# Order of the output-projection units, their router tails and the weight and expert prefetch around them

A Trainium2 kernel in Tile, reviewed for correctness before it was run.

## The reference

~~~python
import math
import jax, jax.numpy as jnp
from jax import lax
import numpy as np
D_MODEL = 1024
BATCH = 1
SEQ = 1024
DEPTH = 1
N_HEADS_ATTN = 8
HEAD_DIM = 64
D_ATTN = N_HEADS_ATTN * HEAD_DIM
Q_BLOCK = 128
D_SSM = D_MODEL // 2
SSM_GROUP = 16
N_SSM_GROUPS = D_SSM // SSM_GROUP
SSM_STATE = 64
DT_MIN = 1e-3
DT_MAX = 1e-1
N_EXPERT_GROUPS = 4
EXPERTS_PER_GROUP = 8
N_EXPERTS = N_EXPERT_GROUPS * EXPERTS_PER_GROUP
TOP_K = 2
D_EXPERT = D_MODEL // 4
D_IN_PROJ = 3 * D_ATTN + N_HEADS_ATTN + D_SSM + 2 * D_MODEL
EPS = 1e-6
NEG_INF = -1e30
kernel_name = "hybrid_fox_s5_hier_moe_block"
def _rmsnorm(x, g):
    xf = x.astype(jnp.float32)
    y = xf * lax.rsqrt(jnp.mean(xf * xf, axis=-1, keepdims=True) + EPS)
    return (y * g.astype(jnp.float32)).astype(x.dtype)
def _forgetting_attention(q, k, v, f_logit):
    b, s, h, d = q.shape
    n_blk = s // Q_BLOCK
    log_f = jax.nn.log_sigmoid(f_logit.astype(jnp.float32))
    cum = jnp.cumsum(log_f, axis=1).transpose(0, 2, 1)
    qf = q.astype(jnp.float32).transpose(0, 2, 1, 3) * (d ** -0.5)
    kf = k.astype(jnp.float32).transpose(0, 2, 1, 3)
    vf = v.astype(jnp.float32).transpose(0, 2, 1, 3)
    q_blk = qf.reshape(b, h, n_blk, Q_BLOCK, d).transpose(2, 0, 1, 3, 4)
    c_blk = cum.reshape(b, h, n_blk, Q_BLOCK).transpose(2, 0, 1, 3)
    pos = jnp.arange(s, dtype=jnp.int32)
    p_blk = pos.reshape(n_blk, Q_BLOCK)
    def one_block(args):
        qb, cb, pb = args
        logits = jnp.einsum('bhqd,bhkd->bhqk', qb, kf) + cb[..., :, None] - cum[:, :, None, :]
        causal = pos[None, :] <= pb[:, None]
        logits = jnp.where(causal, logits, NEG_INF)
        p = jax.nn.softmax(logits, axis=-1)
        return jnp.einsum('bhqk,bhkd->bhqd', p, vf)
    o = lax.map(one_block, (q_blk, c_blk, p_blk))
    return o.transpose(1, 0, 3, 2, 4).reshape(b, s, h, d).astype(v.dtype)
def _linear_combine(a, b):
    a1, b1 = a
    a2, b2 = b
    return a2 * a1, a2 * b1 + b2
def _s5(u, A_re, A_im, log_dt, B_re, B_im, C_re, C_im, D_skip, w_glu):
    f32 = jnp.float32
    b, s, _ = u.shape
    uf = u.astype(f32).reshape(b, s, N_SSM_GROUPS, SSM_GROUP)
    A = lax.complex(A_re.astype(f32), A_im.astype(f32))
    dt = jnp.exp(log_dt.astype(f32))[:, None]
    A_bar = jnp.exp(A * dt)
    Bm = lax.complex(B_re.astype(f32), B_im.astype(f32))
    B_bar = ((A_bar - 1.0) / A)[..., None] * Bm
    Bu = jnp.einsum('bsgc,gpc->bsgp', uf.astype(jnp.complex64), B_bar)
    A_seq = jnp.broadcast_to(A_bar, Bu.shape)
    _, state = lax.associative_scan(_linear_combine, (A_seq, Bu), axis=1)
    Cm = lax.complex(C_re.astype(f32), C_im.astype(f32))
    y = jnp.real(jnp.einsum('gcp,bsgp->bsgc', Cm, state))
    y = y + D_skip.astype(f32).reshape(N_SSM_GROUPS, SSM_GROUP) * uf
    y = jax.nn.gelu(y.reshape(b, s, D_SSM))
    y = y * jax.nn.sigmoid(y @ w_glu.astype(f32))
    return y.astype(u.dtype)
def _hier_moe(x, w_rg, b_rg, w_re, b_re, w_gate, w_up, w_down):
    f32 = jnp.float32
    b, s, d = x.shape
    t = b * s
    xt = x.reshape(t, d)
    g_prob = jax.nn.softmax((xt @ w_rg).astype(f32) + b_rg.astype(f32), axis=-1)
    g_top, g_sel = lax.top_k(g_prob, 1)
    e_logits = ((xt @ w_re).astype(f32) + b_re.astype(f32)).reshape(t, N_EXPERT_GROUPS, EXPERTS_PER_GROUP)
    idx = jnp.broadcast_to(g_sel[:, :, None], (t, 1, EXPERTS_PER_GROUP))
    e_in = jnp.take_along_axis(e_logits, idx, axis=1)[:, 0]
    e_prob = jax.nn.softmax(e_in, axis=-1)
    e_top, e_idx = lax.top_k(e_prob, TOP_K)
    w = g_top * e_top / jnp.sum(e_top, axis=-1, keepdims=True)
    expert_id = g_sel * EXPERTS_PER_GROUP + e_idx
    combine = jnp.sum(jax.nn.one_hot(expert_id, N_EXPERTS, dtype=f32) * w[..., None], axis=1).astype(x.dtype)
    y = jnp.zeros_like(xt)
    for e in range(N_EXPERTS):
        h = jax.nn.silu(xt @ w_gate[e]) * (xt @ w_up[e])
        y = y + combine[:, e:e + 1] * (h @ w_down[e])
    return y.reshape(b, s, d)
def setup_inputs(seed: int = 0) -> dict:
    key = jax.random.key(seed)
    ks = jax.random.split(key, 32)
    f32 = jnp.float32
    nrm = lambda k, shape, scale: (jax.random.normal(k, shape, f32) * scale)
    L = DEPTH
    x = jax.random.normal(ks[0], (BATCH, SEQ, D_MODEL), f32)
    norm_mix_g = 1.0 + nrm(ks[1], (L, D_MODEL), 0.02)
    w_in = nrm(ks[2], (L, D_MODEL, D_IN_PROJ), D_MODEL ** -0.5)
    b_forget = jnp.broadcast_to(jnp.linspace(1.0, 6.0, N_HEADS_ATTN, dtype=f32), (L, N_HEADS_ATTN)) + nrm(ks[3], (L, N_HEADS_ATTN), 0.1)
    q_norm_g = 1.0 + nrm(ks[4], (L, HEAD_DIM), 0.02)
    k_norm_g = 1.0 + nrm(ks[5], (L, HEAD_DIM), 0.02)
    ssm_A_re = -0.5 + nrm(ks[6], (L, N_SSM_GROUPS, SSM_STATE), 0.01)
    ssm_A_im = jnp.pi * jnp.arange(SSM_STATE, dtype=f32)[None, None, :] + nrm(ks[7], (L, N_SSM_GROUPS, SSM_STATE), 0.01)
    ssm_log_dt = jax.random.uniform(ks[8], (L, N_SSM_GROUPS), f32, math.log(DT_MIN), math.log(DT_MAX))
    ssm_B_re = nrm(ks[9], (L, N_SSM_GROUPS, SSM_STATE, SSM_GROUP), (2 * SSM_GROUP) ** -0.5)
    ssm_B_im = nrm(ks[10], (L, N_SSM_GROUPS, SSM_STATE, SSM_GROUP), (2 * SSM_GROUP) ** -0.5)
    ssm_C_re = nrm(ks[11], (L, N_SSM_GROUPS, SSM_GROUP, SSM_STATE), (2 * SSM_STATE) ** -0.5)
    ssm_C_im = nrm(ks[12], (L, N_SSM_GROUPS, SSM_GROUP, SSM_STATE), (2 * SSM_STATE) ** -0.5)
    ssm_D = nrm(ks[13], (L, D_SSM), 1.0)
    w_glu = nrm(ks[14], (L, D_SSM, D_SSM), D_SSM ** -0.5)
    w_proj_attn = nrm(ks[15], (L, D_ATTN, D_MODEL), D_ATTN ** -0.5)
    w_proj_ssm = nrm(ks[16], (L, D_SSM, D_MODEL), D_SSM ** -0.5)
    w_out = nrm(ks[17], (L, D_MODEL, D_MODEL), D_MODEL ** -0.5)
    norm_ffn_g = 1.0 + nrm(ks[18], (L, D_MODEL), 0.02)
    w_router_group = nrm(ks[19], (L, D_MODEL, N_EXPERT_GROUPS), D_MODEL ** -0.5)
    b_router_group = nrm(ks[20], (L, N_EXPERT_GROUPS), 0.01)
    w_router_expert = nrm(ks[21], (L, D_MODEL, N_EXPERTS), D_MODEL ** -0.5)
    b_router_expert = nrm(ks[22], (L, N_EXPERTS), 0.01)
    w_expert_gate = nrm(ks[23], (L, N_EXPERTS, D_MODEL, D_EXPERT), D_MODEL ** -0.5)
    w_expert_up = nrm(ks[24], (L, N_EXPERTS, D_MODEL, D_EXPERT), D_MODEL ** -0.5)
    w_expert_down = nrm(ks[25], (L, N_EXPERTS, D_EXPERT, D_MODEL), D_EXPERT ** -0.5)
    return {"x": x, "norm_mix_g": norm_mix_g, "w_in": w_in, "b_forget": b_forget,
            "q_norm_g": q_norm_g, "k_norm_g": k_norm_g,
            "ssm_A_re": ssm_A_re, "ssm_A_im": ssm_A_im, "ssm_log_dt": ssm_log_dt,
            "ssm_B_re": ssm_B_re, "ssm_B_im": ssm_B_im, "ssm_C_re": ssm_C_re, "ssm_C_im": ssm_C_im,
            "ssm_D": ssm_D, "w_glu": w_glu, "w_proj_attn": w_proj_attn, "w_proj_ssm": w_proj_ssm,
            "w_out": w_out, "norm_ffn_g": norm_ffn_g,
            "w_router_group": w_router_group, "b_router_group": b_router_group,
            "w_router_expert": w_router_expert, "b_router_expert": b_router_expert,
            "w_expert_gate": w_expert_gate, "w_expert_up": w_expert_up, "w_expert_down": w_expert_down}
def reference(x, norm_mix_g, w_in, b_forget, q_norm_g, k_norm_g,
              ssm_A_re, ssm_A_im, ssm_log_dt, ssm_B_re, ssm_B_im, ssm_C_re, ssm_C_im,
              ssm_D, w_glu, w_proj_attn, w_proj_ssm, w_out, norm_ffn_g,
              w_router_group, b_router_group, w_router_expert, b_router_expert,
              w_expert_gate, w_expert_up, w_expert_down):
    b, s, _ = x.shape
    splits = np.cumsum([D_ATTN, D_ATTN, D_ATTN, N_HEADS_ATTN, D_SSM, D_MODEL]).tolist()
    for l in range(DEPTH):
        h = _rmsnorm(x, norm_mix_g[l])
        z = h @ w_in[l]
        q, k, v, f, u_ssm, g_attn, g_ssm = jnp.split(z, splits, axis=-1)
        q = _rmsnorm(q.reshape(b, s, N_HEADS_ATTN, HEAD_DIM), q_norm_g[l])
        k = _rmsnorm(k.reshape(b, s, N_HEADS_ATTN, HEAD_DIM), k_norm_g[l])
        v = v.reshape(b, s, N_HEADS_ATTN, HEAD_DIM)
        y_attn = _forgetting_attention(q, k, v, f + b_forget[l]).reshape(b, s, D_ATTN)
        y_ssm = _s5(u_ssm, ssm_A_re[l], ssm_A_im[l], ssm_log_dt[l], ssm_B_re[l], ssm_B_im[l],
                    ssm_C_re[l], ssm_C_im[l], ssm_D[l], w_glu[l])
        mixed = (jax.nn.sigmoid(g_attn) * (y_attn @ w_proj_attn[l])
                 + jax.nn.sigmoid(g_ssm) * (y_ssm @ w_proj_ssm[l]))
        x = x + mixed @ w_out[l]
        x = x + _hier_moe(_rmsnorm(x, norm_ffn_g[l]), w_router_group[l], b_router_group[l],
                          w_router_expert[l], b_router_expert[l],
                          w_expert_gate[l], w_expert_up[l], w_expert_down[l])
    return x
_drawn_inputs = setup_inputs
def setup_inputs(seed=0):
    import zlib
    import numpy as np
    out = dict(_drawn_inputs(seed))
    spreads = {}
    factors = {'norm_mix_g': 3.413,
     'q_norm_g': 5.862,
     'k_norm_g': 5.147,
     'ssm_A_re': 64.0,
     'ssm_B_im': 3.099,
     'ssm_C_re': 2.802,
     'ssm_C_im': 3.007,
     'b_router_group': 26.952,
     'b_router_expert': 20.531,
     'norm_ffn_g': 4.53}
    for name, (base, spread) in spreads.items():
        noise = np.random.default_rng([zlib.crc32(name.encode()), seed]).standard_normal(out[name].shape)
        drawn = base * np.exp(spread * noise) if base else spread * noise
        out[name] = __import__('jax').numpy.asarray(drawn.astype(out[name].dtype))
    for name, factor in factors.items():
        out[name] = (out[name] * factor).astype(out[name].dtype)
    return out
~~~

## The kernel before

This version passed the check below.

Parts that the change does not touch are left out, as marked.

~~~python
import itertools
import math
from contextlib import ExitStack
import concourse.bass as bass
import concourse.tile as tile
from concourse import mybir
from concourse.masks import make_identity
from concourse._compat import with_exitstack
F32 = mybir.dt.float32
F32R = mybir.dt.float32r
BF16 = mybir.dt.bfloat16
I32 = mybir.dt.int32
U32 = mybir.dt.uint32
AF = mybir.ActivationFunctionType
ALU = mybir.AluOpType
AX = mybir.AxisListType
P = 128
D = 1024
S = 1024
NT = S // P
KD = D // P
H = 8
DH = 64
G = 32
CG = 16
EPS = 1e-6
NEG = -1e30
MAGIC = 12582912.0
TWO_PI = 2.0 * math.pi
GB = 8
NE = 32
CAP = 96
SLOTS = 26
SLOTS2 = 9
SLOTSR = 9
NBLK = (S + CAP - 1) // CAP
@with_exitstack
def hybrid_block(ctx: ExitStack, tc: tile.TileContext, t, out):
    nc = tc.nc
    def pool(stack, name, bufs=1, side=None, space=None):
# ... lines 41 to 45 left out
        return stack.enter_context(tc.tile_pool(name=name, bufs=bufs, **kw))
    PSUM = bass.MemoryType.PSUM
# ... lines 48 to 50 left out
    def mmtile():
        return psA.tile([P, 512], F32, tag="A", name="psA_t")
    def smtile():
        return psB.tile([P, 512], F32, tag="B", name="psB_t")
# ... lines 55 to 57 left out
    def slot(name, shape=(S,), dt=F32, where=None):
        pl, n = where or (slab, SLOTS)
        return pl.tile([P] + list(shape), dt, tag="s4", name=name, bufs=n)
# ... lines 61 to 76 left out
    def gate_load(g):
        raws = []
        for kh in range(2):
            raw = wu.tile([P, 2, 520], F32, name="raw_u", bufs=4).rearrange("p a b -> p (a b)")[:, 0:S].rearrange(
# ... lines 81 to 84 left out
    def x_load(i):
        x_ = xp.tile([P, D], F32, name="x" if i < 4 else "x2", tag="x" if i < 4 else "uS", bufs=4)
        nc.sync.dma_start(x_, t["x"][i * P:(i + 1) * P, :])
        return x_
    gmix = cp.tile([P, KD], F32, name="gmix")
# ... lines 90 to 92 left out
    for k in range(0, KD, 2):
        raw_u.append(wu.tile([P, 2, 520], F32, name="raw_u", bufs=4))
        nc.sync.dma_start(raw_u[-1], w_in3[:, k:k + 2, 1536:2056])
    xs2 = [x_load(i) for i in range(4, NT)]
    dt = tp.tile([P, G], F32, name="dt")
    nc.sync.dma_start(dt, t["ssm_log_dt"].partition_broadcast(P))
    ap2 = tp.tile([G, 2, 2, 64], F32, name="ap2")
# ... lines 100 to 102 left out
    ident = cp.tile([P, P], F32, name="ident")
    make_identity(nc, ident)
    identb = cp.tile([P, P], BF16, name="identb")
    nc.vector.tensor_copy(identb, ident)
    mhalf = cp.tile([P, 4], F32, name="mhalf")
# ... lines 108 to 120 left out
    def gate_products(m, w, n):
# ... lines 122 to 129 left out
        ge = gev.tile([P, 512], F32, name="ge")
# ... lines 131 to 135 left out
    FL = fp.tile([64, S], F32, name="FL")
    FL, Fa = FL[0:H], FL[32:32 + H]
    halves = [slice(0, 512), slice(512, S)]
    def normalize(xs):
        for x_ in xs:
            junk = xp.tile([P, D], F32, name="junk")
            ss = xp.tile([P, 1], F32, name="ss", bufs=4)
            nc.scalar.activation(junk, x_, AF.Square, accum_out=ss)
            nc.vector.tensor_scalar(ss, ss, 1.0 / D, EPS, op0=ALU.mult, op1=ALU.add)
            rstd = xp.tile([P, 1], F32, name="rstd", bufs=4)
# ... lines 146 to 148 left out
    def turn_x(xs, k, hs):
        ps = smtile()
        for r in range(4):
            nc.tensor.transpose(ps[:, r * P:(r + 1) * P], xs[r][:, k * P:(k + 1) * P], ident)
# ... lines 153 to 171 left out
    def store_u(pu, pf, half):
        hs = halves[half]
        for m in range(4):
            dst = uS[m].rearrange("p t j -> p j t")[:, half * 64:half * 64 + 64, :]
            src = pu[m].rearrange("p (j t) -> p j t", t=8)
            if m % 2:
                nc.vector.tensor_copy(dst, src)
            else:
                nc.scalar.copy(dst, src)
        nc.scalar.copy(Fa[:, hs], pf[32:32 + H, :])
# ... lines 182 to 190 left out
    with tc.issue_after(power.ins):
        tri = cp.tile([P, P], F32, name="tri")
# ... lines 193 to 195 left out
        mask_s = cp.tile([P, 256], BF16, name="mask_s")
# ... lines 197 to 199 left out
        mask_m = cp.tile([P, P], BF16, name="mask_m")
# ... lines 201 to 203 left out
        bfor = cp.tile([H, 1], F32, name="bfor")
        nc.gpsimd.dma_start(bfor, t["b_forget"].rearrange("(p o) -> p o", o=1))
        gk2 = cp.tile([P, 1], F32, name="gk2")
        gqt = cp.tile([P, 1], F32, name="gqt")
# ... lines 208 to 210 left out
    xs = xs2
    pu, pf = [mmtile() for _ in range(4)], smtile()
    with tc.issue_after(first_half.ins), tc.issue_after(first_act.ins):
        normalize(xs)
# ... lines 215 to 217 left out
    def exp_acc(dst, src, shape, name):
        xc = tp.tile(shape, F32, name=name + "_x")
        n = tp.tile(shape, F32, name=name + "_n")
        q = tp.tile(shape, F32, name=name + "_q")
        s = tp.tile(shape, I32, name=name + "_s")
        nc.vector.tensor_scalar(xc, src, -87.0, 88.0, op0=ALU.max, op1=ALU.min)
        nc.vector.tensor_scalar(n, xc, 1.0 / math.log(2.0), MAGIC, op0=ALU.mult, op1=ALU.add)
        nc.vector.tensor_scalar(n, n, -MAGIC, None, op0=ALU.add)
# ... lines 226 to 237 left out
    Are = tp.tile([P, G], F32, name="Are")
    Aim = tp.tile([P, G], F32, name="Aim")
    ps = smtile()
    for a, dst in ((0, Are), (1, Aim)):
        nc.tensor.transpose(ps[:, a * G:(a + 1) * G],
                            ap2[:, a].rearrange("g o p -> g (o p)"), ident[0:G, 0:G])
        nc.vector.tensor_copy(dst, ps[:, a * G:(a + 1) * G])
    E = tp.tile([P, 9, G], F32, name="E")
    nc.vector.memset(E[:, 0, :], 1.0)
    rd = tp.tile([P, G], F32, name="rd")
# ... lines 248 to 251 left out
    ph = tp.tile([P, G], F32, name="ph")
    nc.vector.tensor_tensor(ph, Aim, dt, ALU.mult)
    nc.vector.tensor_scalar(ph, ph, 1.0 / TWO_PI, None, op0=ALU.mult)
    wt = tp.tile([P, G], F32, name="wt")
    wrap(ph, wt)
    nc.vector.tensor_scalar(ph, ph, -1.0, None, op0=ALU.mult)
    phh = sp.tile([P, G], F32, name="phh")
    phl = sp.tile([P, G], F32, name="phl")
# ... lines 260 to 263 left out
    qt = sp.tile([P, 1], F32, name="qt")
    nc.vector.memset(qt[0:64], 0.0)
    nc.vector.memset(qt[64:128], 0.25)
    sgn = sp.tile([P, 1], F32, name="sgn")
    nc.vector.memset(sgn[0:64], TWO_PI)
    nc.vector.memset(sgn[64:128], -TWO_PI)
    sg = sp.tile([P, 1], F32, name="sg")
    nc.vector.memset(sg[0:64], 1.0)
    nc.vector.memset(sg[64:128], -1.0)
    tn = tp.tile([P, 9, G], F32, name="tn")
    t2 = tp.tile([P, 9, G], F32, name="t2")
    t3 = tp.tile([P, 9, G], F32, name="t3")
# ... lines 276 to 280 left out
    U1 = tp.tile([P, 9, G], F32, name="U1")
    U2 = tp.tile([P, 9, G], F32, name="U2")
# ... lines 283 to 290 left out
    Cre = sp.tile([P, G, CG], F32, name="Cre")
    Cim = sp.tile([P, G, CG], F32, name="Cim")
    for nm, dst in (("ssm_C_re", Cre), ("ssm_C_im", Cim)):
        cin = tp.tile([P, 4, 2, 64], F32, name="cin", bufs=2)
        src = t[nm].rearrange("(b a) c p -> (a c) b p", a=8)
        nc.sync.dma_start(cin[:, :, 0, :], src)
        nc.sync.dma_start(cin[:, :, 1, :], src)
        ps = smtile()
        for b in range(4):
            nc.tensor.transpose(ps[:, b * P:(b + 1) * P],
                                cin[:, b].rearrange("q o p -> q (o p)"), ident)
        nc.scalar.copy(dst.rearrange("p g c -> p (g c)"), ps)
    Bre = tp.tile([P, G, CG], F32, name="Bre")
    Bim = tp.tile([P, G, CG], F32, name="Bim")
# ... lines 305 to 307 left out
    Dd = tp.tile([CG, G], F32, name="Dd")
    nc.sync.dma_start(Dd, t["ssm_D"].rearrange("(g c) -> c g", c=CG))
    D16 = sp.tile([CG, G, CG], F32, name="D16")
    nc.vector.tensor_tensor(D16, Dd.unsqueeze(2).to_broadcast([CG, G, CG]),
                            ident[0:CG, 0:CG].unsqueeze(1).to_broadcast([CG, G, CG]), ALU.mult)
    sc = [tp.tile([P, G], F32, name=f"sc{a}") for a in range(6)]
# ... lines 314 to 331 left out
    Bbr = sp.tile([P, G, CG], F32, name="Bbr")
    Bbi = sp.tile([P, G, CG], F32, name="Bbi")
    bt = tp.tile([P, G, CG], F32, name="bt")
# ... lines 335 to 342 left out
    Bst = sp.tile([P, G, CG], F32, name="Bst")
    nc.vector.tensor_copy(Bst[0:64], Bbr[0:64])
    nc.vector.tensor_copy(Bst[64:128], Bbi[64:128])
    U1r = sp.tile([P, G, 8], F32, name="U1r")
    U2r = sp.tile([P, G, 8], F32, name="U2r")
    U1g = sp.tile([P, G, 9], F32, name="U1g")
    U2g = sp.tile([P, G, 9], F32, name="U2g")
# ... lines 350 to 353 left out
    E8 = sp.tile([P, G], F32, name="E8")
    nc.vector.tensor_copy(E8, E[:, 8, :])
    j8 = sp.tile([P, P], F32, name="j8")
# ... lines 357 to 361 left out
    uS.extend(xp.tile([P, 8, P], F32, name="uS", tag="uS", bufs=4) for m in range(4))
    store_u(pu, pf, 0)
    pu, pf = [mmtile() for _ in range(4)], smtile()
    raw_gs = [gate_load(g) for g in range(2)]
    gates = {}
    def gate_run(m):
        g = m // 2
        if m % 2 == 0:
            if g + 1 not in gates and g + 1 < 8:
                gates[g + 1] = gate_split(raw_gs[g + 1])
            if g + 2 < 8:
# ... lines 373 to 387 left out
    def forget_sums():
        fl, fa = FL, Fa
        nc.vector.scalar_tensor_tensor(fa, fl, -1.0, fl, op0=ALU.mult, op1=ALU.max)
        nc.scalar.activation(fa, fa, AF.Exp, scale=-1.0)
        nc.scalar.activation(fa, fa, AF.Ln, bias=1.0)
        nc.vector.scalar_tensor_tensor(fl, fl, 0.0, fa, op0=ALU.min, op1=ALU.subtract)
        ones = fs.tile([H, S], F32, name="Fo")
        nc.gpsimd.memset(ones, 1.0)
        nc.gpsimd.dma_start(negF_d[:, 2, :], ones)
        nc.gpsimd.dma_start(negF_d[:, 3, :], ones)
        fm = fs.tile([H, S], F32, name="Fm")
# ... lines 399 to 404 left out
        negFh = fs.tile([H, S], F32R, name="Fh")
# ... lines 406 to 411 left out
    with ExitStack() as st:
# ... lines 413 to 415 left out
        Yg = up.tile([P, 8, 512], F32, name="Yg")
        wp2 = st.enter_context(tc.tile_pool(name="ssm_w", bufs=1, side="right", reuse_waits="tile"))
        uTs = []
        def load_u(b):
            uT = wp2.tile([P, GB, P], F32, name="uT", bufs=3)
# ... lines 421 to 428 left out
        for b in range(G // GB):
# ... lines 430 to 432 left out
            v = wp2.tile([P, GB, P], F32, name="v", tag="t1")
            w = wp2.tile([P, GB, P], F32, name="w", tag="t2")
            CO = wp2.tile([P, GB, P], F32, name="CO")
            SI = wp2.tile([P, GB, P], F32, name="SI")
# ... lines 437 to 446 left out
            HQ = wp2.tile([P, GB, 9, CG], F32, name="HQ")
            PT = wp2.tile([P, GB, 8, CG], F32, name="PT", tag="t4")
            tq = wp2.tile([P, GB, 9, CG], F32, name="tq", tag="t3")
# ... lines 450 to 458 left out
            Mt = wp2.tile([P, GB, P], F32, name="Mt")
            nc.gpsimd.memset(Mt, 0.0)
            Ka = wp2.tile([CG, GB, P], F32, name="Ka")
            for q4 in range(GB // 4):
                ps = smtile()
                for r in range(4):
                    g = q4 * 4 + r
# ... lines 466 to 474 left out
            def turn(dst, src, sl, op):
                zt = wp2.tile([P, 4, P], F32, name="zt", bufs=2)
# ... lines 477 to 481 left out
            zin = wp2.tile([P, GB, P], F32, name="zin")
            uT = uTs[b]
            for q4 in range(GB // 4):
                sl = slice(q4 * 4, q4 * 4 + 4)
                psp = smtile()
                for r in range(4):
                    g = q4 * 4 + r
# ... lines 489 to 491 left out
                Pm = wp2.tile([P, 4, P], F32, name="Pm")
                nc.scalar.copy(Pm, v4(psp))
                px = smtile()
                for r in range(4):
                    nc.tensor.matmul(px[:, r * P:(r + 1) * P], Pm[:, r, :], uT[:, q4 * 4 + r, :],
                                     start=True, stop=True)
                turn(zin[:, sl, :], v4(px), sl, ALU.subtract)
            rho = wp2.tile([P, GB, P], F32, name="rho", tag="t4")
            nc.vector.tensor_copy(rho, E8[:, gs].unsqueeze(2).to_broadcast([P, GB, P]))
            nc.vector.memset(rho[:, :, 0:1], 0.0)
            zc = wp2.tile([P, GB, P], F32, name="zc", tag="t2")
            nc.gpsimd.memset(zc[:, :, 0:1], 0.0)
            for q4 in range(GB // 4):
                sl = slice(q4 * 4, q4 * 4 + 4)
                rs = smtile()
                nc.vector.tensor_tensor_scan(rs, rho[:, sl].rearrange("p g j -> p (g j)"),
                                             zin[:, sl].rearrange("p g j -> p (g j)"),
                                             0.0, op0=ALU.mult, op1=ALU.add)
                turn(zc[:, sl, 1:P], v4(rs)[:, :, 0:P - 1], sl, ALU.add)
                ps = smtile()
                for r in range(4):
                    g = q4 * 4 + r
# ... lines 514 to 526 left out
    with ExitStack() as st:
# ... lines 528 to 536 left out
        yT = gp.tile([P, 4, S], F32, name="yT")
        yTh = gp.tile([P, 4, S], F32R, name="yTh")
        yTl = gp.tile([P, 4, S], F32R, name="yTl")
        for k in range(4):
            for half in range(2):
                ps = smtile()
                for r in range(4):
                    nc.tensor.transpose(ps[:, r * P:(r + 1) * P],
# ... lines 545 to 550 left out
        for m in range(4):
            ms = slice(m * P, m * P + P)
            for n in range(2):
                ns = slice(n * 512, n * 512 + 512)
                ps = smtile()
                for k in range(4):
                    wh, wl = [w_[:, k % 2, ms] for w_ in wgl_[k // 2]]
# ... lines 558 to 560 left out
                sgl = gp.tile([P, 512], F32, name="sgl", bufs=2)
                nc.scalar.activation(sgl, ps, AF.Sigmoid)
                yo = gp.tile([P, 512], F32, name="yo", bufs=2)
# ... lines 564 to 568 left out
    for m in range(12, 16):
        gate_run(m)
    def split_slot(nm, src, cols=slice(0, S), dst=None, where=None):
        raw = slot("yr" + nm, where=where)
        nc.sync.dma_start(raw[:, cols], src)
        yh, yl = dst or (slot("yh" + nm, dt=F32R, where=where), slot("yl" + nm, dt=F32R, where=where))
        nc.scalar.copy(yh[:, cols], raw[:, cols])
        nc.vector.tensor_tensor(yl[:, cols], raw[:, cols], f32(yh[:, cols]), ALU.subtract)
        return yh, yl
    def mixed_weights(a, mg):
        w3 = t["w_proj_attn" if a == 0 else "w_proj_ssm"].rearrange("(k p) f -> p k f", p=P)
        raw = slot("raw_m", (4, 256))
        nc.sync.dma_start(raw, w3[:, :, mg * P:mg * P + 256])
# ... lines 582 to 592 left out
    def mixed_group(ys, mg, wg, emit, grp, pss, by_tokens=False):
        ws, gts = wg
        for n, j in [(n, j) for n in range(2) for j in range(2)] if by_tokens else [(n, j) for j in range(2) for n in range(2)]:
            ns = slice(n * 512, n * 512 + 512)
            ps = pss[2 * j + n] if pss else mmtile()
            for k in grp:
                yh, yl = ys[k]
# ... lines 600 to 611 left out
    def mixed_ssm():
# ... lines 613 to 623 left out
        for mg in range(0, KD, 2):
            wg = wg if mg == 0 else mixed_weights(1, mg)
            yield from mixed_group(ys, mg, wg, emit, (0, 1, 2, 3), None)
    gev_stack.close()
    st = ctx.enter_context(ExitStack())
    ap_ = pool(st, "att", 1, side="right")
    sel = ap_.tile([P, 2, P], F32R, name="sel")
# ... lines 631 to 633 left out
    def run_all(*gens):
        live = [[g, n, lo, hi, 0] for g, n, lo, hi in gens]
        while live:
            x = min(live, key=lambda v: v[2] + (v[4] + 0.5) / v[1] * (v[3] - v[2]))
            try:
                next(x[0])
# ... lines 640 to 644 left out
    def proj_weights(pr):
        parts = []
        for k2 in range(0, KD, 2):
            wh = wq.tile([P, 2, 384], F32R, name="wqh", bufs=5)
            wl = wq.tile([P, 2, 384], F32R, name="wql", bufs=5)
            raw = wq.tile([P, 2, 3, P], F32, name="raw_q", bufs=2)
# ... lines 651 to 658 left out
    def new_pair(pr):
# ... lines 660 to 662 left out
        p_.V = ap_.tile([P, NT, 2, 2, 64], F32R, name="V", bufs=2)
# ... lines 664 to 671 left out
    def proj(p_, half):
        qk = slot("qk", (4, 256))
        ss = ap_.tile([P, 4, 4], F32, name="ss", bufs=2)
        rstd = ap_.tile([P, 4, 4], F32, name="rstd", bufs=2)
# ... lines 676 to 701 left out
    def prep(p_, half):
        qk = p_.qk
        ns = slice(half * 512, half * 512 + 512)
        pk = smtile()
        for r in range(4):
            nc.tensor.transpose(pk[:, r * P:(r + 1) * P], qk[:, r, 128:256], ident)
        pq = smtile()
        for r in range(4):
            nc.tensor.transpose(pq[:, r * P:(r + 1) * P], qk[:, r, 0:128], ident)
        yield
        for a in range(2):
            rows = slice(a * 64, a * 64 + 64)
            kx, ky = p_.KX[a], p_.KY[a]
            qx = ap_.tile([P, 512], F32R, tag="QX", name="QX", bufs=4)
            qy = ap_.tile([P, 512], F32R, tag="QY", name="QY", bufs=4)
# ... lines 717 to 726 left out
        for a in range(2):
            kx, qx = p_.KX[a], p_.QX[a, half]
            mx = ap_.tile([P, 2, 4], F32, name="mx", bufs=2)
            for r in range(4):
                i = half * 4 + r
                qs = slice(r * P, r * P + P)
                for c in range(half + 1):
                    valid = min(512, (i + 1) * P - c * 512)
                    n = max(256, valid)
                    ps = smtile()
                    diag = (c == half)
                    nc.tensor.matmul(ps[:, :n], qx[0:66, qs], kx[0:66, c * 512:c * 512 + n],
                                     start=True, stop=not diag)
                    if diag:
                        nc.tensor.matmul(ps[:, valid - P:valid], identb, mask_m,
                                         start=False, stop=True)
                    nc.vector.tensor_reduce(mx[:, c, r:r + 1], ps[:, :valid], axis=AX.X, op=ALU.max)
                yield
            if half:
                nc.vector.tensor_tensor(mx[:, 0, :], mx[:, 0, :], mx[:, 1, :], ALU.max)
            ps = smtile()
            nc.tensor.transpose(ps[0:4, 0:P], mx[:, 0, :], ident)
            mh = ap_.tile([4, P], F32R, name="mh", bufs=2)
            ml = ap_.tile([4, P], F32R, name="ml", bufs=2)
# ... lines 751 to 755 left out
    def attend(p_, c, last=None):
        nkt = 4 * c + 4
        yu = ap_.tile([P, 512], F32, name="yu", bufs=1)
        sums = []
        for a in range(2):
            kx, qx, ky, qy = p_.KX[a], p_.QX[a, c], p_.KY[a], p_.QY[a, c]
            acc = psA.tile([P, 512], F32, tag="A", name="acc")
            sm = ap_.tile([P, 512], F32, name="sm", bufs=2)
# ... lines 764 to 769 left out
            for kt in range(nkt):
                ks = slice(kt * P, kt * P + P)
                o0 = max(0, kt * P - c * 512)
                diag = kt >= 4 * c
                if 512 - o0 < 256:
                    o0 -= P
                    d0, dn = 0, 256
                else:
                    d0, dn = 128, 128
                n = 512 - o0
                ps = smtile()
                nc.tensor.matmul(ps[:, :n], ky[:, ks], qy[:, o0:], start=True, stop=False)
                if diag:
                    nc.tensor.matmul(ps[:, 0:dn], identb, mask_s[:, d0:d0 + dn], start=False, stop=False)
                nc.tensor.matmul(ps[:, :n], kx[0:68, ks], qx[0:68, o0:], start=False, stop=True)
                pH = ap_.tile([P, 512], F32R, name="pH", bufs=4)
                pL = ap_.tile([P, 512], F32R, tag="pL", name="pL", bufs=4)
                nc.scalar.activation(pH[:, :n], ps[:, :n], AF.Exp)
                pe = ap_.tile([P, 512], F32, name="pe", bufs=3) if kt else sm
# ... lines 789 to 792 left out
                late.append((kt, o0, n, pH, pL))
                if len(late) > 3:
                    values(*late.pop(0))
                yield
# ... lines 797 to 801 left out
            sh = ap_.tile([P, 512], F32R, name="sh", bufs=1)
            nc.scalar.copy(sh, sm)
            sl = ap_.tile([P, 512], F32R, tag="pL", name="sl", bufs=4)
            nc.vector.tensor_tensor(sl, sm, f32(sh), ALU.subtract)
            sums += [(a, sh), (a, sl)]
            yield
        ps = smtile() if last is not None else mmtile()
        for j, (a, v) in enumerate(sums):
            nc.tensor.matmul(ps, sel[:, a], v, start=(j == 0), stop=(j == 3))
# ... lines 811 to 824 left out
    for pr in range(4):
        if pr < 3:
            nxt = new_pair(pr + 1)
            run_all((attend(cur, 0), 10, 0.1, 1), (proj(nxt, 0), 12, 0, 1), (prep(cur, 1), 10, 0.25, 1))
            if pr < 2:
                run_all((attend(cur, 1), 18, 0.1, 1), (proj(nxt, 1), 12, 0, 1), (prep(nxt, 0), 10, 0.3, 1))
            else:
                fill = mixed_ssm()
                run_all((attend(cur, 1), 18, 0.1, 1), (proj(nxt, 1), 12, 0, 0.9), (prep(nxt, 0), 10, 0.3, 1),
                        (itertools.islice(fill, 5), 5, 0.9, 1.1))
            cur = nxt
        else:
            wq_stack.close()
            slab2 = pool(ctx, "slab2")
            S2 = (slab2, SLOTS2)
            y3 = []
            ya, wgs = [], []
            def ready_a():
                for k in range(3):
                    ya.append(split_slot("a", yaT_d[k * P:(k + 1) * P, :], where=S2))
                    yield
                for mg in (0, 2):
# ... lines 847 to 853 left out
    SR = (slabR, SLOTSR)
    S1 = (slab, SLOTS)
    mxw = [SR] * 4 + [S2] + [SR] * 3
    mxh, mxl = {}, {}
    def emit_a(m, ns, ps, gt):
# ... lines 859 to 861 left out
        for q in range(2):
            v = m // 4, 2 * n + q
            if m % 4 == 0:
                mxh[v] = slot("mxh", (4, 256), F32R)
                mxl[v] = slot("mxl", (4, 256), F32R, where=mxw.pop(0))
            mh, ml = mxh[v][:, m % 4], mxl[v][:, m % 4]
            gq = gt[:, q * 256:q * 256 + 256]
            nc.scalar.copy(mh, gq)
            nc.vector.tensor_tensor(ml, gq, f32(mh), ALU.subtract)
    def go(gen):
        for _ in gen:
            pass
    pss = [[mmtile() for _ in range(4)], [smtile() for _ in range(4)]]
    for q in range(2):
        go(mixed_group(ya, 2 * q, wgs[q], emit_a, (0, 1, 2), pss[q]))
    ya.append(split_slot("a", yaT_d[384:512, 0:512], slice(0, 512), y3.pop()))
    wo3 = t["w_out"].rearrange("(k p) f -> p k f", p=P)
    wos, wos_raw = {}, {}
    def out_loads(n):
        for c in range(len(wos_raw), len(wos_raw) + n):
            h, k2 = c // 4, c % 4
            raw = slot("raw_o", (2, 512), where=S2)
            tc.keep_in_program_order(nc.sync.dma_start(raw, wo3[:, 2 * k2:2 * k2 + 2, h * 512:h * 512 + 512]))
            wos_raw[h, k2] = raw
    def out_splits(n):
        for c in range(len(wos), len(wos) + n):
            raw = wos_raw[c // 4, c % 4]
            wh, wl = slot("woh", (2, 512), F32R), slot("wol", (2, 512), F32R)
            nc.scalar.copy(wh, raw)
            nc.vector.tensor_tensor(wl, raw, f32(wh), ALU.subtract)
            wos[c // 4, c % 4] = wh, wl
    def out_weights(n):
        out_loads(n)
        out_splits(n)
    wg = mixed_weights(0, 4)
    for q in range(2):
        go(mixed_group(ya, 2 * q, wgs[q], emit_a, (3,), pss[q]))
        if q == 0:
            wgn = mixed_weights(0, 6)
            out_weights(2)
    go(mixed_group(ya, 4, wg, emit_a, (0, 1, 2, 3), [mmtile() for _ in range(4)]))
    out_weights(3)
    go(mixed_group(ya, 6, wgn, emit_a, (0, 1, 2, 3), None, True))
    out_loads(3)
    rp = pool(ctx, "rout")
    gid = rp.tile([P, 4, 8], F32, name="gid")
    nc.gpsimd.iota(gid, pattern=[[1, 4], [0, 8]], base=0, channel_multiplier=0,
                   allow_small_or_imprecise_dtypes=True)
    gid = gid.rearrange("p a b -> p (a b)")
    trib = rp.tile([P, P], BF16, name="trib")
    nc.vector.tensor_copy(trib, tri)
    oneb = rp.tile([P, P], BF16, name="oneb")
    nc.vector.memset(oneb, 1.0)
    run = rp.tile([P, NE], BF16, name="run")
    nc.vector.memset(run, 0.0)
    iocap = rp.tile([P, CAP], F32, name="iocap")
    nc.gpsimd.iota(iocap, pattern=[[1, CAP]], base=0, channel_multiplier=0,
                   allow_small_or_imprecise_dtypes=True)
    place = rp.tile([P, 2], F32, name="place")
# ... lines 921 to 924 left out
    spot = rp.tile([P, NT, 2], I32, name="spot")
    ent = rp.tile([P, NT, 2, 2], F32, name="ent")
    for a in range(2):
        nc.gpsimd.iota(ent[:, :, a, 0:1], pattern=[[P, NT], [0, 1]], base=0, channel_multiplier=1,
                       allow_small_or_imprecise_dtypes=True)
    xn_d = tc.dram_tile([S, D], F32, name="xn_d")
    tbl_d = tc.dram_tile([NE * CAP * NBLK, 2], F32, name="tbl_d")
    def load_expert(e, raws, wd):
        if isinstance(e, int):
            sel = lambda ap: ap[e]
        else:
            sel = lambda ap: ap[bass.ds(e, 1)].rearrange("o a b -> (o a) b")
        wd3 = sel(t["w_expert_down"]).rearrange("(p j) f -> p j f", j=2)
# ... lines 938 to 980 left out
    ORDER = [(o % 4) * 8 + o // 4 for o in range(NE)]
    def place_of(nm, shape, tiles, c, where):
        def get():
            if c not in tiles:
                tiles[c] = slot(nm, shape, where=where)
            return tiles[c]
        return get
    RAW = [[S2] * 4, [S2] * 4, [S1] * 4, [S1] * 4, [S1, S1, SR, SR]]
    SET = [o % 5 for o in range(NE)]
    WD = [[S1] * 2, [SR] * 2, [SR] * 2, [S1] * 2, [S2, SR]]
    raw_t, wd_t, ws_t = {}, {}, {}
    ahead = [load_expert(ORDER[o], [place_of("raw_e", (4, 256), raw_t, (SET[o], q), RAW[SET[o]][q]) for q in range(4)],
                         [place_of("wd", (S,), wd_t, (o % 5, j), WD[o % 5][j]) for j in range(2)]) for o in range(NE)]
    got = []
    AHEAD = {0: [(0, 6)], 2: [(1, 6)], 8: [(2, 4)], 12: [(3, 6), (4, 2)], 14: [(4, 2)]}
    ix = rp.tile([CAP, NE], I32, name="ix")
    wts = rp.tile([CAP, NE], F32, name="wts")
    empty = rp.tile([P, NE], F32, name="empty")
    cnt = rp.tile([P, NE], F32, name="cnt")
    XG = []
    def rows_tile(where):
        XG.append(slot("XG", where=where) if where is SR else where.tile([P, S], F32, name="XG"))
        nc.gpsimd.memset(XG[-1], 0.0)
    ptab = mmtile()
    with ExitStack() as st:
        xp = pool(st, "x1p", 1, side="right")
        gfB = xp.tile([P, D], F32, name="gfB")
        nc.sync.dma_start(gfB, t["norm_ffn_g"].partition_broadcast(P))
        wrt = xp.tile([P, KD, 40], F32, name="wrt")
        nc.vector.memset(wrt[:, :, 4:8], 0.0)
        nc.sync.dma_start(wrt[:, :, 0:4], t["w_router_group"].rearrange("(k p) f -> p k f", p=P))
        nc.sync.dma_start(wrt[:, :, 8:40], t["w_router_expert"].rearrange("(k p) f -> p k f", p=P))
        gcol = xp.tile([P, KD], F32, name="gcol")
        nc.sync.dma_start(gcol, t["norm_ffn_g"].rearrange("(k p) -> p k", p=P))
        nc.vector.tensor_tensor(wrt, wrt, gcol.unsqueeze(2).to_broadcast([P, KD, 40]), ALU.mult)
        rbias = xp.tile([P, 40], F32, name="rbias")
        nc.vector.memset(rbias[:, 4:8], NEG)
        nc.sync.dma_start(rbias[:, 0:4], t["b_router_group"].partition_broadcast(P))
        nc.sync.dma_start(rbias[:, 8:40], t["b_router_expert"].partition_broadcast(P))
        x1s = {}
        def product(i, n):
            if i not in x1s:
                x1s[i] = slot("x1", where=(SR, S2)[i - NT + 2]) if i >= NT - 2 else xp.tile([P, D], F32, name="x1", bufs=2)
                nc.gpsimd.dma_start(x1s[i], t["x"][i * P:(i + 1) * P, :])
            x1 = x1s[i]
            ns = slice(n * 512, n * 512 + 512)
            ps = mmtile()
            for k in range(KD):
                if k == KD // 2:
                    yield
                mh, ml = [v[k // 4, i // 2][:, k % 4, i % 2 * P:i % 2 * P + P] for v in (mxh, mxl)]
                wh, wl = [v[:, k % 2, :] for v in wos[n, k // 2]]
                nc.tensor.matmul(ps, mh, wh, start=(k == 0), stop=False)
                nc.tensor.matmul(ps, mh, wl, start=False, stop=False)
                nc.tensor.matmul(ps, ml, wh, start=False, stop=(k == KD - 1))
            nc.vector.tensor_tensor(x1[:, ns], ps, x1[:, ns], ALU.add)
        def tail(i):
            order = [n for j, n in units if j == i]
            x1 = x1s[i]
            ts_ = slice(i * P, (i + 1) * P)
            junk = xp.tile([P, 512], F32, name="junk1", bufs=1)
            ss = xp.tile([P, 2], F32, name="ss1", bufs=5)
            apart = i >= NT // 2
            for h in range(2):
                if apart or h == 0:
                    pl = smtile()[:, 0:40]
                n = order[h]
                ps = smtile()
                for r in range(4):
                    k = n * 4 + r
                    nc.tensor.transpose(ps[:, r * P:(r + 1) * P], x1[:, k * P:(k + 1) * P], ident)
                xT = xp.tile([P, 4, P], F32, name="xT1", bufs=2)
                xf = xT.rearrange("p a b -> p (a b)")
                nc.scalar.copy(xf[:, 0:256], ps[:, 0:256])
                nc.vector.tensor_copy(xf[:, 256:512], ps[:, 256:512])
                nc.scalar.activation(junk, x1[:, n * 512:n * 512 + 512], AF.Square, accum_out=ss[:, h:h + 1])
                for r in range(4):
                    k = n * 4 + r
                    nc.tensor.matmul(pl, xT[:, r, :], wrt[:, k, :], start=((apart or h == 0) and r == 0),
                                     stop=((apart or h == 1) and r == 3))
                if h == 0:
                    if apart:
                        first = xp.tile([P, 40], F32, name="first", bufs=4)
                        nc.vector.tensor_copy(first, pl)
                    yield
            if apart:
                nc.vector.tensor_tensor(first, pl, first, ALU.add)
                pl = first
            nc.gpsimd.dma_start(out[ts_, :], x1)
            rstd = xp.tile([P, 1], F32, name="rstd1", bufs=2)
            nc.vector.tensor_tensor(rstd, ss[:, 0:1], ss[:, 1:2], ALU.add)
            nc.vector.tensor_scalar(rstd, rstd, 1.0 / D, EPS, op0=ALU.mult, op1=ALU.add)
            nc.gpsimd.tensor_tensor(rstd, rstd, mhalf[:, 0:1], ALU.pow)
            sm = lambda nm, n=1, dt_=F32: xp.tile([P, n], dt_, name=nm, bufs=2)
            lg = sm("lg", 40)
            nc.vector.scalar_tensor_tensor(lg, pl, rstd, rbias, op0=ALU.mult, op1=ALU.add)
            g8 = lg[:, 0:8]
            gm = sm("gm", 8)
            nc.vector.max(gm, g8)
            gi = xp.tile([P, 8], U32, name="gi")
            nc.vector.max_index(gi, gm, g8)
# ... lines 1082 to 1088 left out
            le = xp.tile([P, 32], F32, name="le")
            nc.vector.tensor_scalar(le, gid, gf, NEG, op0=ALU.not_equal, op1=ALU.mult)
            nc.vector.tensor_tensor(le, le, lg[:, 8:40], ALU.add)
            em = sm("em", 8)
            nc.vector.max(em, le)
            ei = xp.tile([P, 8], U32, name="ei")
            nc.vector.max_index(ei, em, le)
# ... lines 1096 to 1102 left out
            tes = [xp.tile([P, 2, NE], F32, name="te", bufs=4) for a in range(2)]
            for a in range(2):
                nc.vector.tensor_scalar(tes[a][:, 0, :], oh[a], ent[:, i, a, 0:1], None, op0=ALU.mult)
            yield
            pp = smtile()
            nc.tensor.matmul(pp[:, 0:32], trib, mb, start=True, stop=False)
            nc.tensor.matmul(pp[:, 0:32], oneb, run, start=False, stop=True)
# ... lines 1110 to 1118 left out
            jk = xp.tile([P, 32], F32, name="jk")
            for a in range(2):
# ... lines 1121 to 1124 left out
                at = xp.tile([P, CAP], F32, name="at", bufs=2)
                nc.vector.tensor_scalar(at, iocap, pos[:, a:a + 1], None, op0=ALU.is_equal)
                nc.tensor.matmul(ptab[0:CAP, 0:2 * NE], at, te.rearrange("p f e -> p (f e)"),
                                 start=(i == 0 and a == 0), stop=(i == NT - 1 and a == 1))
            nc.vector.scalar_tensor_tensor(spot[:, i, :], pos, float(NE), ef, op0=ALU.mult, op1=ALU.add)
            xn = xp.tile([P, D], F32, name="xn1", bufs=1)
            if i < NT - 1:
                nc.vector.scalar_tensor_tensor(xn, x1, rstd, gfB, op0=ALU.mult, op1=ALU.mult)
                nc.gpsimd.dma_start(xn_d[ts_, :], xn)
            else:
                a, b = slice(0, 512), slice(512, D)
                nc.vector.scalar_tensor_tensor(xn[:, a], x1[:, a], rstd, gfB[:, a], op0=ALU.mult, op1=ALU.mult)
                nc.scalar.activation(xn[:, b], x1[:, b], AF.Copy, scale=rstd)
                nc.gpsimd.tensor_tensor(xn[:, b], xn[:, b], gfB[:, b], ALU.mult)
                nc.sync.dma_start(xn_d[ts_, a], xn[:, a])
                ends["store"] = nc.sync.dma_start(xn_d[ts_, b], xn[:, b])
        ends = {}
        units = [(0, 0), (1, 0), (0, 1), (1, 1), (2, 0), (2, 1), (3, 0), (3, 1)] + [(i, n) for n in (1, 0) for i in range(4, NT)]
        tails = {}
        def behind_products(u):
            if 0 < u <= len(units):
                i = units[u - 1][0]
                next(tails.setdefault(i, tail(i)))
            if u > 1 and units[u - 2] in done:
                next(tails[units[u - 2][0]], None)
        done = [u for o, u in enumerate(units) if u[0] in [v[0] for v in units[:o]]]
        for u, (i, n) in enumerate(units):
            for o, m in AHEAD.get(u, ()):
                for _ in range(m):
                    r_ = next(ahead[o])
                got[o:] = [r_]
            if u == 8:
                rows_tile(SR)
                rows_tile(SR)
            pr = product(i, n)
            next(pr)
            if u == 1:
                out_splits(3)
            behind_products(u)
            for _ in pr:
                pass
        behind_products(len(units))
        behind_products(len(units) + 1)
        for _ in range(2):
            next(ahead[2])
        for _ in range(2):
            r_ = next(ahead[4])
        pc = smtile()
        nc.tensor.matmul(pc[:, 0:NE], oneb, run, start=True, stop=True)
        nc.vector.tensor_scalar(empty, pc[:, 0:NE], place[:, 0:1], place[:, 1:2], op0=ALU.is_le, op1=ALU.mult)
# ... lines 1175 to 1183 left out
    def turn_rows(xg):
        xh = mt.tile([P, KD, CAP], F32R, name="xh")
        xl = mt.tile([P, KD, CAP], F32R, name="xl")
        for kk in range(2):
            ps = smtile()
            for r in range(4):
                pe = nc.tensor.transpose(ps[:, r * CAP:(r + 1) * CAP], xg[0:CAP, kk * 4 + r::8], ident[0:CAP, 0:CAP])
# ... lines 1191 to 1205 left out
    def hidden(ps):
        si = mt.tile([CAP, 256], F32, name="si", bufs=1)
        nc.scalar.activation(si, ps[:, 0:256], AF.Silu)
        hh = mt.tile([CAP, 256], F32, name="hh", bufs=1)
        dve = nc.vector.tensor_tensor(hh, ps[:, 256:512], si, ALU.mult)
        yield dve
        ph = smtile()
        for j in range(2):
            nc.tensor.transpose(ph[:, j * CAP:(j + 1) * CAP], hh[:, j::2], ident[0:CAP, 0:CAP])
        hT = mt.tile([P, 2, CAP], F32, name="hT2")
        act = nc.scalar.copy(hT.rearrange("p a b -> p (a b)"), ph[:, 0:2 * CAP])
        yield hT, act
    def down(hT, wd, ix, wcol, apart=()):
        R = mt.tile([CAP, D], F32, name="R")
# ... lines 1220 to 1225 left out
        sc = nc.gpsimd.indirect_dma_start(out=out[:, :],
                                          out_offset=bass.IndirectOffsetOnAxis(ap=ix, axis=0),
                                          in_=R, in_offset=None, bounds_check=S - 1, oob_is_err=False,
                                          compute_op=ALU.add)
        for other in apart:
            tc.declare_no_dep(sc.ins, other.ins, reason="disjoint rows")
        return act, sc, pe
# ... lines 1233 to 1239 left out
    tick = em_.tile([P, 1], F32, name="tick")
# ... lines 1241 to 1245 left out
    last_dve = nc.vector.tensor_copy(tick, tick)
    w_now = got[0]
    got.append(r_)
    got.extend([None] * (NE - 5))
    def load(o, n):
        if o < NE:
            for _ in range(n):
                got[o] = next(ahead[o])
    with after(ends["act"]):
        sp = split_first(got[0][0], 0)
        ws = next(sp)
    with after(last_dve):
# ... lines 1258 to 1261 left out
    load(5, 4)
    sp = split_expert(got[1][0], 1)
    next(sp)
    load(6, 2)
    behind, act, dve = None, ends["act"], last_dve
    scs = []
    for o in range(NE):
# ... lines 1269 to 1271 left out
        if o + 1 < NE:
            w_next = got[o + 1]
            if o:
                with after(act, dve):
# ... lines 1276 to 1283 left out
        if behind:
            with after(pe):
                _, sc, pe = down(*behind, apart=scs[-3:])
            scs.append(sc)
            load(o + 4, 2)
# ... lines 1289 to 1296 left out
        w_now = w_next
    down(*behind, apart=scs[-3:])
    nblk = em_.tile([1, 2], F32, name="nblk")
    nc.vector.tensor_reduce(nblk[:, 0:1], cnt[0:1, :], axis=AX.X, op=ALU.max)
    nc.vector.tensor_scalar(nblk[:, 0:1], nblk[:, 0:1], 1.0 / CAP, 0.5 - 0.5 / CAP, op0=ALU.mult, op1=ALU.add)
    nc.vector.tensor_scalar(nblk[:, 1:2], nblk[:, 0:1], MAGIC, -MAGIC, op0=ALU.add, op1=ALU.add)
    cnti = em_.tile([1, NE + 1], I32, name="cnti")
# ... lines 1304 to 1307 left out
    with tc.If(nb > 1):
# ... lines 1309 to 1311 left out
        nc.gpsimd.dma_start(tbl_d.rearrange("(b p e) f -> p b (e f)", p=CAP, e=NE),
                            pad[0:CAP].rearrange("p e f -> p (e f)").unsqueeze(1).to_broadcast([CAP, NBLK, 2 * NE]))
        for i in range(NT):
            for a in range(2):
                nc.gpsimd.indirect_dma_start(
                    out=tbl_d[:, :], out_offset=bass.IndirectOffsetOnAxis(ap=spot[:, i, a:a + 1], axis=0),
                    in_=ent[:, i, a, :], in_offset=None)
        with tc.For_i(1, nb, 1) as b:
            with tc.For_i(0, NE, 1) as e:
                ne = nc.values_load(cnti[0:1, bass.ds(e, 1)], min_val=0, max_val=S)
                with tc.If(ne > b * CAP):
                    td = em_.tile([CAP, 2], F32, name="td")
                    nc.sync.dma_start(td, tb4[bass.ds(b, 1), :, bass.ds(e, 1), :].rearrange("b p e f -> (b p) (e f)"))
                    dx = em_.tile([CAP, 1], I32, name="dx")
# ... lines 1326 to 1334 left out
_INS = ["x", "norm_mix_g", "w_in", "b_forget", "q_norm_g", "k_norm_g",
# ... lines 1336 to 1339 left out
def kernel(**inputs):
# ... lines 1341 to 1345 left out
    for name in _INS:
        a = _np.ascontiguousarray(inputs[name])
        arrays[f"in_{name}"] = a
        args[name] = nc.dram_tensor(f"in_{name}", a.shape, mybir.dt.from_np(a.dtype),
                                    kind="ExternalInput").ap()[0]
    out = nc.dram_tensor("out_rows", (S, D), F32, kind="ExternalOutput").ap()
# ... lines 1352 to 1356 left out
~~~

## The change

The version reorders the output projection so that token tiles 0 to 3 run their first column half before their second, as tiles 4 to 7 already ran one half of each tile before the other. The second half of `w_out` then need not be split before the projection starts, so one split is done behind each of the first four units. Router logits of every tile become two half sums added on VectorE. To make room, `x1` of tiles 2 and 3 goes to the right slab, and expert 1's loads move later in two parts.

~~~diff
--- before.py
+++ after.py
@@ -899,9 +899,10 @@
         if q == 0:
             wgn = mixed_weights(0, 6)
             out_weights(2)
     go(mixed_group(ya, 4, wg, emit_a, (0, 1, 2, 3), [mmtile() for _ in range(4)]))
-    out_weights(3)
+    out_weights(2)
+    out_loads(1)
     go(mixed_group(ya, 6, wgn, emit_a, (0, 1, 2, 3), None, True))
     out_loads(3)
     rp = pool(ctx, "rout")
     gid = rp.tile([P, 4, 8], F32, name="gid")
@@ -991,9 +992,9 @@
     raw_t, wd_t, ws_t = {}, {}, {}
     ahead = [load_expert(ORDER[o], [place_of("raw_e", (4, 256), raw_t, (SET[o], q), RAW[SET[o]][q]) for q in range(4)],
                          [place_of("wd", (S,), wd_t, (o % 5, j), WD[o % 5][j]) for j in range(2)]) for o in range(NE)]
     got = []
-    AHEAD = {0: [(0, 6)], 2: [(1, 6)], 8: [(2, 4)], 12: [(3, 6), (4, 2)], 14: [(4, 2)]}
+    AHEAD = {0: [(0, 6)], 4: [(1, 4)], 8: [(2, 4)], 11: [(1, 2)], 12: [(3, 6), (4, 2)], 14: [(4, 2)]}
     ix = rp.tile([CAP, NE], I32, name="ix")
     wts = rp.tile([CAP, NE], F32, name="wts")
     empty = rp.tile([P, NE], F32, name="empty")
     cnt = rp.tile([P, NE], F32, name="cnt")
@@ -1019,9 +1020,9 @@
         nc.sync.dma_start(rbias[:, 8:40], t["b_router_expert"].partition_broadcast(P))
         x1s = {}
         def product(i, n):
             if i not in x1s:
-                x1s[i] = slot("x1", where=(SR, S2)[i - NT + 2]) if i >= NT - 2 else xp.tile([P, D], F32, name="x1", bufs=2)
+                x1s[i] = slot("x1", where=S2 if i == NT - 1 else SR) if i in (2, 3, NT - 2, NT - 1) else xp.tile([P, D], F32, name="x1", bufs=2)
                 nc.gpsimd.dma_start(x1s[i], t["x"][i * P:(i + 1) * P, :])
             x1 = x1s[i]
             ns = slice(n * 512, n * 512 + 512)
             ps = mmtile()
@@ -1039,12 +1040,10 @@
             x1 = x1s[i]
             ts_ = slice(i * P, (i + 1) * P)
             junk = xp.tile([P, 512], F32, name="junk1", bufs=1)
             ss = xp.tile([P, 2], F32, name="ss1", bufs=5)
-            apart = i >= NT // 2
             for h in range(2):
-                if apart or h == 0:
-                    pl = smtile()[:, 0:40]
+                pl = smtile()[:, 0:40]
                 n = order[h]
                 ps = smtile()
                 for r in range(4):
                     k = n * 4 + r
@@ -1055,18 +1054,15 @@
                 nc.vector.tensor_copy(xf[:, 256:512], ps[:, 256:512])
                 nc.scalar.activation(junk, x1[:, n * 512:n * 512 + 512], AF.Square, accum_out=ss[:, h:h + 1])
                 for r in range(4):
                     k = n * 4 + r
-                    nc.tensor.matmul(pl, xT[:, r, :], wrt[:, k, :], start=((apart or h == 0) and r == 0),
-                                     stop=((apart or h == 1) and r == 3))
+                    nc.tensor.matmul(pl, xT[:, r, :], wrt[:, k, :], start=(r == 0), stop=(r == 3))
                 if h == 0:
-                    if apart:
-                        first = xp.tile([P, 40], F32, name="first", bufs=4)
-                        nc.vector.tensor_copy(first, pl)
+                    first = xp.tile([P, 40], F32, name="first", bufs=4)
+                    nc.vector.tensor_copy(first, pl)
                     yield
-            if apart:
-                nc.vector.tensor_tensor(first, pl, first, ALU.add)
-                pl = first
+            nc.vector.tensor_tensor(first, pl, first, ALU.add)
+            pl = first
             nc.gpsimd.dma_start(out[ts_, :], x1)
             rstd = xp.tile([P, 1], F32, name="rstd1", bufs=2)
             nc.vector.tensor_tensor(rstd, ss[:, 0:1], ss[:, 1:2], ALU.add)
             nc.vector.tensor_scalar(rstd, rstd, 1.0 / D, EPS, op0=ALU.mult, op1=ALU.add)
@@ -1138,29 +1134,29 @@
                 nc.gpsimd.tensor_tensor(xn[:, b], xn[:, b], gfB[:, b], ALU.mult)
                 nc.sync.dma_start(xn_d[ts_, a], xn[:, a])
                 ends["store"] = nc.sync.dma_start(xn_d[ts_, b], xn[:, b])
         ends = {}
-        units = [(0, 0), (1, 0), (0, 1), (1, 1), (2, 0), (2, 1), (3, 0), (3, 1)] + [(i, n) for n in (1, 0) for i in range(4, NT)]
+        units = [(i, n) for n in range(2) for i in range(4)] + [(i, n) for n in (1, 0) for i in range(4, NT)]
         tails = {}
         def behind_products(u):
-            if 0 < u <= len(units):
-                i = units[u - 1][0]
+            for v in ([], [0], [1, 2])[u - 1] if 0 < u < 4 else [u - 1][:max(0, min(u, len(units) + 1 - u))]:
+                i = units[v][0]
                 next(tails.setdefault(i, tail(i)))
             if u > 1 and units[u - 2] in done:
                 next(tails[units[u - 2][0]], None)
         done = [u for o, u in enumerate(units) if u[0] in [v[0] for v in units[:o]]]
         for u, (i, n) in enumerate(units):
             for o, m in AHEAD.get(u, ()):
                 for _ in range(m):
                     r_ = next(ahead[o])
-                got[o:] = [r_]
+                got[o:o + 1] = [r_]
             if u == 8:
                 rows_tile(SR)
                 rows_tile(SR)
             pr = product(i, n)
             next(pr)
-            if u == 1:
-                out_splits(3)
+            if u < 4:
+                out_splits(1)
             behind_products(u)
             for _ in pr:
                 pass
         behind_products(len(units))
~~~

## The check

The check is the build for the chip, then a run in the instruction-level simulator with its race detector on. The run must end, and the outputs must be finite and agree with the reference within bounds. The ways it can end:

A. it passes
B. a data race: two accesses to the same memory (SBUF, PSUM or DRAM) that nothing orders, a PSUM bank conflict among them
C. a semaphore race: a wait that different increments can meet, or an increment or clear that is not ordered with a wait and can change what the wait sees
D. deadlock or hang: instructions wait on each other for ever, whether the build finds the cycle, the simulator stops, or the run times out
E. NaN or inf turns up in an output or on the way
F. wrong values: finite, but they differ from the reference by more than the check allows
G. a read of memory that was never written or still holds another tile's data, or an access out of bounds
H. the build refuses the kernel: no space, an operand or instruction that the hardware rules do not allow, or a check of the builder such as low-precision accumulation
I. the chip stops the program with an error

## The review, before the run

The main risk is slot exhaustion: live tiles are counted per pool in code order.

**Output weights.** Loads are 2+2+1+3 = 8. Splits are 2+2 before the projection and four from `if u < 4: out_splits(1)`, also 8. Units 0 to 3 are n=0 and read `wos[0, 0..3]`, the four splits already made. Unit 4 is the first n=1 unit and comes after the split at u=3. Safe.

**slab2, 9 slots.**
- At u=0, one `mxl` (key (1,0)), four `raw_o` and four `raw_e` of expert 0 make exactly 9.
- At u=4 the four `raw_o` are dead, so 1+4+4 = 9.
- `mxl` (1,0) serves tiles 0 and 1 and dies at unit 5. `x1` of tile 7 takes that slot at u=11.

**slabR, 9 slots (the tightest place).**
- Seven `mxl` plus `x1` of tiles 2 and 3 make 9 at u=3.
- Units 5 and 7 end the use of (0,0), (0,1) and (1,1). Those three slots serve both `XG` at u=8 and `x1` of tile 6 at u=10.
- Tails 2 and 3 finish in `behind_products(8)` and `(9)`, before expert 1's two `wd` at u=11: four `mxl`, two `XG`, one `x1`, two `wd` = 9.
- Unit 13 frees two for the `raw_e` pair at u=14. Unit 15 and tail 6 free three for the last `wd` tiles.
- This count takes `load_expert` to yield four raws, then two `wd`. Its body is not shown, but the `RAW` and `WD` tables fit that order.

**slab, 26 slots.** Eight `mxh`, sixteen `woh`/`wol` and two `wd` = 26 at u=3. Units 0 to 7 free four `mxh` for expert 2 at u=8. Units 8 to 11 free eight for u=12. Same totals as before.

**Tail schedule.** The new `for v in` gives nothing for u=0 and 1, [0] for 2, [1,2] for 3, [u-1] for 4 to 16, and nothing for 17.
- Every unit gets exactly one `next`, always after its product has ended.
- The third step follows from `units[u - 2] in done`, with `None` as default, so no StopIteration escapes.
- Third steps run in tile order 0 to 7, so `run` and the `ptab` start/stop flags stay correct.

**Tail buffers.**
- `first` has 4 buffers: tiles 0 to 3 hold four, all dead before tile 4 starts at u=9. Tiles 4 to 7 repeat this.
- `ss` has 5, enough.
- `rstd1` and the `sm` tiles with 2, and `te` with 4, see at most two overlapping tails, the pattern tiles 4 to 7 already used.
- In-pool `x1` (2) now holds tiles 0, 1, 4, 5. Tails 0 and 1 end at u=6 and u=7, before u=8 and u=9.

**PSUM.** `pl` is now taken for each half, fully written by four matmuls with `start=(r == 0)`, and evacuated at once. No `psB` bank is held across a yield any more. `ptab` is first written at u=6 and leaves the other `psA` banks to the products. A product open over its yield has its own bank, so no zero region is cleared under it.

**Prefetch list.** `got[o:o + 1] = [r_]` is needed because expert 1 returns at u=11, after expert 2. The old slice would have dropped entry 2. Lengths go 1, 2, 3, 3, 4, 5, 5.

**Ordering.** Tile tracks `x1`, `xn_d` and `out` as before. No new manual exemption appears.

**Numerics.** For tiles 0 to 3 the logits are two fp32 half sums added on VectorE rather than one PSUM chain. Only a near tie in the router could flip. Tiles 4 to 7 already did this and passed.

Least trusted: the slabR count, which reaches 9 of 9 several times. Each reuse waits only on work earlier in the code, so no cycle forms.

A 87%, B 2%, C 1%, D 5%, E 0.5%, F 2%, G 1%, H 1%, I 0.5%

Forecast: A.

## The result

The version passed the check. It also gave the right result on a Trainium2 chip.

## An earlier try

An earlier version of this change gave wrong values:

~~~text
output 0 (1, 1024, 1024): relative error 2.949e-01 (under 2e-2 is asked for); farthest at (0, 183, 962): 51.961387634277344 for -22.490222930908203
~~~

From that version to this one:

~~~diff
--- before.py
+++ after.py
@@ -1142,19 +1142,19 @@
                 i = units[v][0]
                 next(tails.setdefault(i, tail(i)))
             if u > 1 and units[u - 2] in done:
                 next(tails[units[u - 2][0]], None)
         done = [u for o, u in enumerate(units) if u[0] in [v[0] for v in units[:o]]]
         for u, (i, n) in enumerate(units):
             for o, m in AHEAD.get(u, ()):
                 for _ in range(m):
                     r_ = next(ahead[o])
-                got[o:] = [r_]
+                got[o:o + 1] = [r_]
             if u == 8:
                 rows_tile(SR)
                 rows_tile(SR)
             pr = product(i, n)
             next(pr)
             if u < 4:
                 out_splits(1)
             behind_products(u)
             for _ in pr:
~~~

## Which parts matter

Each of these was run through the same check:

- the change without its part at lines 1023 to 1046 (from `x1s[i] = slot("x1", where=(SR, S2)[i - NT + 2]) if i >= NT - 2 else xp`) of the kernel before: deadlocked ("DeadlockException: Deadlock detected! / Tile x1_6881 (needed by I-6882, InstDMACopy from kernel.py::1025) is waiting for a slot of tag 'x1' (without tag= or offset=, a tile's tag is its name) of pool 'x1p' (bufs=2); all of that tag's slots are held by x1_6817, x1_6849. / Tile raw_e_7340 (needed by I-7341, InstDMACopy from kernel.py::943) is waiting for a slot of tag 's4' of pool 'slab' (bufs=26); all of that tag's slots are held by mxh_6480, mxh_6489, mxh_6493, mxh_6601, mxh_6619, mxh_6623, raw_e_7336, raw_e_7338, wd_6813, wd_6815, woh_6532, woh_6536, wo")

## Why

**List slots of the prefetched experts.** The earlier try decides this place. Its only difference is `got[o:] = [r_]` against `got[o:o + 1] = [r_]`. The new `AHEAD` returns to expert position 1 at u=11, after position 2 at u=8.
- With the open slice the list is r0, r1, r2 after u=8, and u=11 cuts it to r0, r1.
- At u=12, `got[3:]` and `got[4:]` then append at indices 2 and 3. At u=14, `got[4:]` appends at index 4.
- Positions 2, 3 and 4 so hold the entries of 3, 4 and 4. Through `ORDER`, expert 16 gets the weights of 24, and 24 gets those of 1.
- The length is still 5, so no index fails. The symptom the check printed is wrong values, relative error 2.949e-01.

With the bounded slice each entry lands at its own index. `w_next = got[o + 1]` depends on that.

**`x1` of tiles 2 and 3.** The run that left out lines 1023 to 1046 deadlocked.
- The tile numbers in its message can be counted. Units 0 and 1 each use 32 numbers: `x1` tile, DMA, `ps` tile, 24 matmuls, two split tiles, two split instructions and one add. From 6817 that gives 6849 and 6881, the `x1` of token tiles 0, 1 and 2.
- In code order the holders are written at u=0 and u=1, and the waiter at u=2. The first tail step of tile 2 reads the waiter at u=3.
- The holders are still needed by the tail steps of tile 0 at u=5 and u=6, and of tile 1 at u=6 and u=7.
- So the waiter waits for readers that stand later in the code. Those readers also queue behind it: the tail of tile 2 takes a tag "B" tile at u=3, before tile 0's second tail step takes its own at u=5, and one tag is first written in code order. The message does not print this last link; it is read from the code.
- The second waiter, raw_e_7340, stands later still. Six of the eight `mxh` tiles are among the holders it names.

In the version under check, `slot("x1", where=S2 if i == NT - 1 else SR)` gives tiles 2 and 3 their own slots at once. The two-buffer tag next serves tiles 4 and 5 at u=8 and u=9, after tails 0 and 1 end at u=6 and u=7.

**Router logits.** The same left-out part also restored one `pl` shared by both halves for tiles 0 to 3. In the new order four such tiles would be open from u=4 until the second steps begin at u=5. `pss` keeps four tiles of each PSUM pool at once, and the Trainium skill's "PSUM — Partial Sum Buffer" gives eight banks, so tag "B" has four slots at most. No slot would be left for the next transpose. Taking a new `pl` for each half, and copying the first half's sums to `first` before the first `yield`, avoids this. The message, which is printed cut off, names no tag "B" waiter in the part shown, and this second reason is not run separately.

**slabR.** Seven `mxl` and two `x1` fill all nine slots at u=3. Expert 1's two `wd` tiles, as placed before at u=2, would raise the demand to ten at u=2 and eleven at u=3. The new list loads them at u=11, when four `mxl`, two `XG`, one `x1` and two `wd` make nine. The old placement with the new order is not run.

**Weights.** Loads are 2+2+1+3 and splits 2+2+4, eight each. The last split stands at u=3, before unit 4 first uses `wos[1, ...]`. A split placed after the product code that reads its entry would fail with a missing key in Python; not run.

**Not settled.** The body of `load_expert` is left out, so the four-raws-then-two-`wd` order is inferred from the tables. No run separates the `out_loads(1)` change or the split timing.

## On a chip

The version also gave the right result on a Trainium2 chip, so for that run the simulator's pass left no open question of correctness. Whether it is faster, and whether other inputs with near ties in the router logits agree, rests on nothing shown.

## The review in hindsight

The forecast was right. Two steps decided it.

The review noticed that expert 1 returns after expert 2: "The old slice would have dropped entry 2." That is the exact fault of the earlier try. The account stops one step short, since the entries of 3 and 4 also land one place early and the final length hides it. Its list of lengths "1, 2, 3, 3, 4, 5, 5" holds for the bounded slice. The broken one gives 1, 2, 3, 2, 3, 4, 5 and ends at the same 5, so the length alone proves nothing.

It also closed the `x1` tag with trips: "Tails 0 and 1 end at u=6 and u=7, before u=8 and u=9." The run with that part left out shows this is a load-bearing place.

The least trust went to slabR. That count is tight and holds if `load_expert` yields in the inferred order, but the runs shown failed elsewhere: in the `got` list and in the two-buffer `x1` tag. The review also says that no `psB` bank is held across a yield, without counting the four open `pl` tiles that the shared form would have needed in the new order.

## What to carry to other kernels

When work units are reordered, write down for each buffered tag the trip that first writes each tile and the trip of its last reader. A waiter must not stand before the last readers of the tiles it waits for if those readers queue behind it; the left-out run deadlocked, by the reading of the code above, on that.

When a prefetch schedule no longer goes in index order, check every list update that assumes it does. A slice assignment open at the end can drop later entries and shift the next ones without an error, as in the earlier try, where the output comparison showed it.
